# Retuned start-up loading and transposes, convolution work split, variance pairing on GpSimd, and final reload of the token sums

A Trainium2 kernel in raw Bass, reviewed for correctness before it was run.

## The reference

~~~python
import jax, jax.numpy as jnp
from jax import lax
import numpy as np
D_MODEL = 1024
BATCH = 1
SEQ = 256
DEPTH = 2
CONV_DIM = D_MODEL // 2
CONV_WIDTH = 31
POOL_WINDOWS = (2, 4, 8, 16)
N_POOL_GROUPS = len(POOL_WINDOWS)
POOL_DIM = D_MODEL // 2
POOL_GROUP_DIM = POOL_DIM // N_POOL_GROUPS
POOL_GROUP_OUT = D_MODEL // N_POOL_GROUPS
IN_SPLITS = (CONV_DIM, 2 * CONV_DIM, 2 * CONV_DIM + POOL_DIM, 2 * CONV_DIM + POOL_DIM + D_MODEL)
IN_COLS = 2 * CONV_DIM + POOL_DIM + 2 * D_MODEL
D_FF = 2816
N_EXPERTS = 8
TOP_K = 2
D_FF_EXPERT = 3584
RMS_EPS = 1e-6
LN_EPS = 1e-5
kernel_name = "hybrid_conv_pool_gated_moe_trunk"
def rms_norm(x, g):
    xf = x.astype(jnp.float32)
    y = xf * lax.rsqrt(jnp.mean(xf * xf, axis=-1, keepdims=True) + RMS_EPS)
    return (y * g.astype(jnp.float32)).astype(x.dtype)
def layer_norm(x, g, b):
    xf = x.astype(jnp.float32)
    mu = jnp.mean(xf, axis=-1, keepdims=True)
    xc = xf - mu
    var = jnp.mean(xc * xc, axis=-1, keepdims=True)
    y = xc * lax.rsqrt(var + LN_EPS) * g.astype(jnp.float32) + b.astype(jnp.float32)
    return y.astype(x.dtype)
def swiglu(h, w_gate, w_up, w_down):
    return (jax.nn.silu(h @ w_gate) * (h @ w_up)) @ w_down
def conformer_conv(a, b, dw, dw_b, ln_g, ln_b, w_conv_out):
    u = a * jax.nn.sigmoid(b)
    u = lax.conv_general_dilated(
        u, dw[:, None, :].astype(u.dtype), window_strides=(1,),
        padding=[(CONV_WIDTH - 1, 0)],
        dimension_numbers=("NWC", "WIO", "NWC"),
        feature_group_count=u.shape[-1]) + dw_b
    u = jax.nn.silu(layer_norm(u, ln_g, ln_b))
    return u @ w_conv_out
def multiscale_pool(p, w_pool, pool_scale):
    B, S, _ = p.shape
    pf = p.astype(jnp.float32).reshape(B, S, N_POOL_GROUPS, POOL_GROUP_DIM)
    cs = jnp.cumsum(pf, axis=1)
    pos = jnp.arange(S, dtype=jnp.int32)
    deltas = []
    for g, w in enumerate(POOL_WINDOWS):
        csg = cs[:, :, g]
        prev = jnp.pad(csg, ((0, 0), (w, 0), (0, 0)))[:, :S]
        count = jnp.minimum(pos + 1, w).astype(jnp.float32)[:, None]
        deltas.append((csg - prev) / count - pf[:, :, g])
    d = jnp.stack(deltas, axis=2).astype(p.dtype)
    y = jnp.einsum("bsgc,gco->bsgo", d, w_pool).reshape(B, S, D_MODEL)
    return y * pool_scale
def hybrid_mixer(h, w_in, conv_dw, conv_dw_b, conv_ln_g, conv_ln_b, w_conv_out,
                 w_pool, pool_scale, w_out):
    proj = h @ w_in
    a, b, p, gc, gp = jnp.split(proj, IN_SPLITS, axis=-1)
    yc = conformer_conv(a, b, conv_dw, conv_dw_b, conv_ln_g, conv_ln_b, w_conv_out)
    yp = multiscale_pool(p, w_pool, pool_scale)
    merged = jax.nn.sigmoid(gc) * yc + jax.nn.sigmoid(gp) * yp
    return merged @ w_out
def moe_ffn(h, router_w, w_gate, w_up, w_down):
    B, S, D = h.shape
    t = h.reshape(B * S, D)
    logits = (t @ router_w).astype(jnp.float32)
    top_v, top_i = lax.top_k(logits, TOP_K)
    top_p = jax.nn.softmax(top_v, axis=-1)
    comb = jnp.sum(jax.nn.one_hot(top_i, N_EXPERTS, dtype=jnp.float32) * top_p[..., None],
                   axis=1).astype(h.dtype)
    y = jnp.zeros_like(t)
    for e in range(N_EXPERTS):
        y = y + comb[:, e:e + 1] * swiglu(t, w_gate[e], w_up[e], w_down[e])
    return y.reshape(B, S, D)
def setup_inputs(seed: int = 0) -> dict:
    key = jax.random.key(seed)
    ks = iter(jax.random.split(key, 32))
    n_dense = (DEPTH + 1) // 2
    n_moe = DEPTH // 2
    f32 = jnp.float32
    def nrm(shape, scale):
        return jax.random.normal(next(ks), shape, f32) * scale
    def gain(shape):
        return 1.0 + 0.02 * jax.random.normal(next(ks), shape, f32)
    return {
        "x": nrm((BATCH, SEQ, D_MODEL), 1.0),
        "mix_norm": gain((DEPTH, D_MODEL)),
        "w_in": nrm((DEPTH, D_MODEL, IN_COLS), D_MODEL ** -0.5),
        "conv_dw": nrm((DEPTH, CONV_WIDTH, CONV_DIM), CONV_WIDTH ** -0.5),
        "conv_dw_b": nrm((DEPTH, CONV_DIM), 0.02),
        "conv_ln_g": gain((DEPTH, CONV_DIM)),
        "conv_ln_b": nrm((DEPTH, CONV_DIM), 0.02),
        "w_conv_out": nrm((DEPTH, CONV_DIM, D_MODEL), CONV_DIM ** -0.5),
        "w_pool": nrm((DEPTH, N_POOL_GROUPS, POOL_GROUP_DIM, POOL_GROUP_OUT), POOL_GROUP_DIM ** -0.5),
        "pool_scale": gain((DEPTH, D_MODEL)),
        "w_out": nrm((DEPTH, D_MODEL, D_MODEL), D_MODEL ** -0.5),
        "ffn_norm": gain((DEPTH, D_MODEL)),
        "dense_w_gate": nrm((n_dense, D_MODEL, D_FF), D_MODEL ** -0.5),
        "dense_w_up": nrm((n_dense, D_MODEL, D_FF), D_MODEL ** -0.5),
        "dense_w_down": nrm((n_dense, D_FF, D_MODEL), D_FF ** -0.5),
        "router_w": nrm((n_moe, D_MODEL, N_EXPERTS), D_MODEL ** -0.5),
        "moe_w_gate": nrm((n_moe, N_EXPERTS, D_MODEL, D_FF_EXPERT), D_MODEL ** -0.5),
        "moe_w_up": nrm((n_moe, N_EXPERTS, D_MODEL, D_FF_EXPERT), D_MODEL ** -0.5),
        "moe_w_down": nrm((n_moe, N_EXPERTS, D_FF_EXPERT, D_MODEL), D_FF_EXPERT ** -0.5),
        "final_norm": gain((D_MODEL,)),
    }
def reference(x, mix_norm, w_in, conv_dw, conv_dw_b, conv_ln_g, conv_ln_b, w_conv_out,
              w_pool, pool_scale, w_out, ffn_norm, dense_w_gate, dense_w_up, dense_w_down,
              router_w, moe_w_gate, moe_w_up, moe_w_down, final_norm):
    for layer in range(DEPTH):
        h = rms_norm(x, mix_norm[layer])
        x = x + hybrid_mixer(h, w_in[layer], conv_dw[layer], conv_dw_b[layer],
                             conv_ln_g[layer], conv_ln_b[layer], w_conv_out[layer],
                             w_pool[layer], pool_scale[layer], w_out[layer])
        h = rms_norm(x, ffn_norm[layer])
        i = layer // 2
        if layer % 2 == 0:
            x = x + swiglu(h, dense_w_gate[i], dense_w_up[i], dense_w_down[i])
        else:
            x = x + moe_ffn(h, router_w[i], moe_w_gate[i], moe_w_up[i], moe_w_down[i])
    return rms_norm(x, final_norm)
_drawn_inputs = setup_inputs
def setup_inputs(seed=0):
    import zlib
    import numpy as np
    out = dict(_drawn_inputs(seed))
    spreads = {}
    factors = {}
    for name, (base, spread) in spreads.items():
        noise = np.random.default_rng([zlib.crc32(name.encode()), seed]).standard_normal(out[name].shape)
        drawn = base * np.exp(spread * noise) if base else spread * noise
        out[name] = __import__('jax').numpy.asarray(drawn.astype(out[name].dtype))
    for name, factor in factors.items():
        out[name] = (out[name] * factor).astype(out[name].dtype)
    return out
~~~

## The kernel before

This version passed the check below.

Parts that the change does not touch are left out, as marked.

~~~python
from contextlib import ExitStack
import numpy as np
import concourse.bass as bass
from concourse import mybir
ALU = mybir.AluOpType
ACT = mybir.ActivationFunctionType
AX_X = mybir.AxisListType.X
F32 = mybir.dt.float32
F32R = mybir.dt.float32r
I32 = mybir.dt.int32
P = 128
UNIT = 2048
RAW = 7
RMS_EPS, LN_EPS = 1e-6, 1e-5
SPLIT = 3
OVER = 3
TABLE = 1 + 8 + OVER + 1
NOWHERE = -1000.0
class Seen:
    def __init__(self, per_item):
        self.per_item, self.n, self.item = per_item, {}, None
    def at(self, sem, n):
# ... lines 23 to 27 left out
def trunk_kernel(nc, x, mix_norm, w_in, conv_dw, conv_dw_b, conv_ln_g, conv_ln_b, w_conv_out, w_pool, pool_scale,
                 w_out, ffn_norm, dense_w_gate, dense_w_up, dense_w_down, router_w, moe_w_gate, moe_w_up,
                 moe_w_down, final_norm, out):
    _, S, D = x.shape
    L = w_in.shape[0]
    TAPS, CD = conv_dw.shape[1:]
    GROUPS, GD, GO = w_pool.shape[1:]
    FD = dense_w_gate.shape[2]
    E, _, FE = moe_w_gate.shape[1:]
    TB = S // P
    KD = D // P
    CC = CD // P
    N = 512
    PAD = TAPS - 1
    WINDOWS = (2, 4, 8, 16)
    REACH = max(WINDOWS)
    PRODS = 6
    SHARED = 13
    PRODUCTS = [(1, j) for j in range(TAPS)] + [(3, j) for j in range(SHARED)]
    DVE_TAPS = [(0, j) for j in range(TAPS)]
    for j in range(TAPS):
        DVE_TAPS.append((2, j))
        while len(DVE_TAPS) - TAPS - (j + 1) < (j + 1) * (TAPS - SHARED) // TAPS:
            DVE_TAPS.append((3, SHARED + len(DVE_TAPS) - TAPS - (j + 1)))
    assert sorted(PRODUCTS + DVE_TAPS) == [(c, j) for c in range(4) for j in range(TAPS)]
    ADDS, PRODUCT_USED, first_of, last_add = [], [0] * len(PRODUCTS), {}, {}
    for n, (c, j) in enumerate(PRODUCTS):
# ... lines 55 to 62 left out
    CONV_STEPS = len(DVE_TAPS) + 3
    FC = FE // N
    DC = FD // N
# ... lines 66 to 76 left out
    GATES = 3 * CD
# ... lines 78 to 96 left out
    MIXER = 2 * 7 + 1 + 2 + 4
    STREAM = mixer_units(0) + dense_units() + mixer_units(1)
    U0 = len(STREAM)
    UI = FC * 6
# ... lines 101 to 111 left out
    PER_ITEM = dict(hi_ready=UI, lo_ready=UI, unit_used=UI, silu_ready=FC, act_ready=FC,
# ... lines 113 to 115 left out
    PLACES = RAW + 3
    OFTEN = {p: turn for turn, first in ((0, 0), (4, 4)) for p in (first, first + 9, first + 17, first + 25, first + 34)}
# ... lines 118 to 122 left out
    FIRST, PIECES = 2, 4
# ... lines 124 to 140 left out
    FIRST_TURN = [0, 1, 2] * 2 + [0, 1, 2, 3] * 9
    TURN = [0, 1, 2, 3] * 4 + [0, 1, 2] * 2 + [0, 1, 2, 3] * 5
# ... lines 143 to 159 left out
    xn_rows = nc.dram_tensor("xn_rows", [S, D], F32).ap()
    sums = nc.dram_tensor("sums", [S + P, D], F32).ap()
    with ExitStack() as ctx:
        def sb(name, shape, dt=F32):
            return ctx.enter_context(nc.sbuf_tensor(name, shape, dt))
        def sem(name):
            return ctx.enter_context(nc.semaphore(name))
# ... lines 167 to 235 left out
        SLOT_ROW, MINUS_SLOT_ROW, NEXT_SHARE, SHARE = (small[:, i:i + 1] for i in range(8, 12))
# ... lines 237 to 252 left out
        w_lo = [w_lo_3[:, i, :] for i in range(SPLIT)] + [hT_lo[:, :, :].rearrange("p k s -> p (k s)")]
        place = [raw[:, i, :] for i in range(RAW)]
        place += [mix[:, 0:UNIT], gates[:, 1, :, :].rearrange("p a d -> p (a d)"), work[:, :, :].rearrange("p b d -> p (b d)")]
        bank = [ctx.enter_context(nc.psum_tensor(f"bank{i}", [P, N], F32)) for i in range(8)]
        piece_landed = [sem(f"piece_landed{i}") for i in range(FIRST * PIECES)]
        raw_landed = [sem(f"raw_landed{i}") for i in range(PLACES)]
        hi_ready, lo_ready, unit_used = sem("hi_ready"), sem("lo_ready"), sem("unit_used")
        x_landed = [sem(f"x_landed{h}") for h in range(2)]
        vecs_landed, late_landed = sem("vecs_landed"), sem("late_landed")
        taps_landed, rw_landed = sem("taps_landed"), sem("rw_landed")
        gain_landed, consts_ready, pool_step = sem("gain_landed"), sem("consts_ready"), sem("pool_step")
        vecT_done, vecs_ready = sem("vecT_done"), sem("vecs_ready")
        tapsT_done, taps_ready = sem("tapsT_done"), sem("taps_ready")
        gained, right_ready, left_ready, out_stored = sem("gained"), sem("right_ready"), sem("left_ready"), sem("out_stored")
        gate_passed, item_step = sem("gate_passed"), sem("item_step")
        sumsq_ready, meansq_ready, rstd_ready = sem("sumsq_ready"), sem("meansq_ready"), sem("rstd_ready")
        first_xT_done = sem("first_xT_done")
        xT_done, hT_hi_ready, hT_ready = sem("xT_done"), sem("hT_hi_ready"), sem("hT_ready")
        x_ready, dve_step = sem("x_ready"), sem("dve_step")
        left_done = sem("left_done")
        sig_ready, u_ready, p_ready = sem("sig_ready"), sem("u_ready"), sem("p_ready")
        gates_ready, gate_p_scaled = sem("gates_ready"), sem("gate_p_scaled")
        uT_done, uT_ready, conv_step = sem("uT_done"), sem("uT_ready"), sem("conv_step")
        prod_ready, prod_added = sem("prod_ready"), sem("prod_added")
        pooled_done, dT_hi_ready, dT_ready = sem("pooled_done"), sem("dT_hi_ready"), sem("dT_ready")
        mean_done, centred, centred_sq, var_done = sem("mean_done"), sem("centred"), sem("centred_sq"), sem("var_done")
        std_ready, normed, silu_conv = sem("std_ready"), sem("normed"), sem("silu_conv")
        cT_ready = sem("cT_ready")
        yp_merged, yc_gated, merged_ready = sem("yp_merged"), sem("yc_gated"), sem("merged_ready")
        silu_ready, act_ready = sem("silu_ready"), sem("act_ready")
        actT_landed, actT_hi, actT_ready = sem("actT_landed"), sem("actT_hi"), sem("actT_ready")
        rw_hi_ready, rw_ready, xn_hi_ready = sem("rw_hi_ready"), sem("rw_ready"), sem("xn_hi_ready")
        gate_copied, gate_gathered = sem("gate_copied"), sem("gate_gathered")
# ... lines 286 to 296 left out
        class MixerBanks:
            def __init__(self, low, high, x0, x1):
                self.low, self.high, self.x = low, high, x0 + x1
                self.u = x0
# ... lines 301 to 308 left out
        class DenseBanks:
            def __init__(self, low, high, x0, x1):
                self.low, self.high, self.x = low, high, x0 + x1
                self.out = (x0, x1)
# ... lines 313 to 315 left out
        DENSE = DenseBanks(*MIX0.following())
        MIX1 = MixerBanks(*DENSE.following())
        R_LOW, R_HIGH, R_X0, R_X1 = MIX1.following()
        R_X = R_X0 + R_X1
        LOGITS_T, LOGITS, RANK, TOTAL = R_HIGH[0], R_HIGH[1], 3, R_HIGH[1]
        FIRST_TURNED = (6, 7, 2, 3)
        assert R_LOW == (0, 1) and R_HIGH == (4, 5) and set(R_X) == {2, 3, 6, 7}
        def paired_blocks(banks):
            return lambda k: bank[banks[k // 2]][:, (k % 2) * S:(k % 2 + 1) * S]
        def spread_blocks(k):
            return bank[(MIX0.x + MIX0.high + MIX0.x[:2])[k]][:, 0:S]
        mT_hi = lambda k: (dT_hi, cT_hi)[k // 4][:, (k % 4) * S:(k % 4 + 1) * S]
        mT_lo = lambda k: (dT_lo, cT_lo)[k // 4][:, (k % 4) * S:(k % 4 + 1) * S]
        V_MIX, V_FFN, V_CB, V_LG, V_LB = 0, 16, 32, 40, 48
        EARLY_ROWS, LATE_ROWS = 16, 40
        block = ctx.enter_context(nc.Block())
        @block.sync
        def _(sp):
            seen = Seen(PER_ITEM)
            def load(n, unit):
                blocks, width, source = unit[:3]
                slot, _, before = where(n, seen.item is not None)
                if before is not None:
                    sp.wait_ge(lo_ready, seen.at(lo_ready, pieces(before + 1)))
                elif slot >= RAW:
                    sp.wait_ge(unit_used, U0 - 2)
                dst = place[slot][:, 0:blocks * width].rearrange("p (k n) -> p k n", k=blocks)
                if isinstance(source, tuple):
                    half = width // 2
                    sp.dma_start(dst[:, :, 0:half], source[0]()).then_inc(raw_landed[slot], 16)
                    sp.dma_start(dst[:, :, half:], source[1]()).then_inc(raw_landed[slot], 16)
                elif len(unit) == 4:
                    dst = dst.rearrange("p k (s n) -> p k s n", s=unit[3])
                    for i in range(unit[3]):
                        sp.dma_start(dst[:, :, i, :], source()[:, :, i, :]).then_inc(raw_landed[slot], 16)
                else:
                    sp.dma_start(dst, source()).then_inc(raw_landed[slot], 16)
            def load_pieces(n, unit):
                dst = place[n][:, :].rearrange("p (k s n) -> p k s n", k=PIECES, s=unit[3])
                for k in range(PIECES):
                    sp.dma_start(dst[:, k, :, :], unit[2]()[:, k, :, :]).then_inc(piece_landed[PIECES * n + k], 16)
            def load_x(h):
                half = slice(h * N, (h + 1) * N)
                sp.dma_start(xs[:, :, half], x[0].rearrange("(b p) d -> p b d", p=P)[:, :, half]).then_inc(x_landed[h], 16)
            for n in range(FIRST):
                load_x(n)
                load_pieces(n, STREAM[n])
            for n, unit in enumerate(STREAM[FIRST:], FIRST):
                load(n, unit)
            for j, unit in enumerate(item_units(0)):
                load(U0 + j, unit)
            with sp.Fori(1, E) as i:
                seen.item = i
                for j, unit in enumerate(item_units(i)):
                    load(U0 + j, unit)
            seen.item = None
            sp.wait_ge(tables_ready, 1)
            n_items = sp.value_load(items[0:1, 0:1], min_val=E, max_val=E + OVER)
            with sp.If(n_items > E):
                with sp.Fori(E, n_items) as i:
                    seen.item = i
                    e = sp.value_load(items[0:1, bass.ds(i - (E - 1), 1)], min_val=0, max_val=E - 1)
                    for j, unit in enumerate(item_units(e)):
                        load(U0 + j, unit)
            sp.wait_ge(scattered, n_items * 16)
            for b in range(TB):
                sp.dma_start(xs[:, b, :], sums[b * P:(b + 1) * P, :]).then_inc(sums_landed, 16)
            for b in range(TB):
                sp.wait_ge(left_ready, b + 1)
                sp.dma_start(out[0, b * P:(b + 1) * P, 0:N], xs[:, b, 0:N]).then_inc(out_stored, 16)
            sp.wait_ge(out_stored, 16 * 2 * TB)
            sp.wait_ge(last_stored, 16)
        def run_items(eng, seen, unit, item):
            base = dict(seen.n)
# ... lines 390 to 407 left out
        def _(pool):
# ... lines 409 to 459 left out
            for l in range(L):
                for c, first, n, before_this in ADDS:
                    pool.wait_ge(prod_ready, len(PRODUCTS) * l + n + 1)
                    if before_this:
                        pool.wait_ge(prod_added, len(ADDS) * l + before_this)
                    part = conv[:, c, :] if first is None else tap_prod[:, (len(PRODUCTS) * l + first) % PRODS, :]
                    pool.tensor_tensor(conv[:, c, :], part, tap_prod[:, (len(PRODUCTS) * l + n) % PRODS, :],
                                       ALU.add).then_inc(prod_added, 1)
                pool.wait_ge(gain_landed, seen.next(gain_landed, 16))
                pool.wait_ge(gates_ready, seen.next(gates_ready, 2 * TB))
                for h in range(2):
                    for b in range(TB):
                        pool.wait_ge(gates_ready, seen.next(gates_ready))
                        part = gate_p[:, b, h * N:(h + 1) * N]
                        pool.tensor_tensor(part, part, row_gain[:, h * N:(h + 1) * N], ALU.mult).then_inc(gate_p_scaled, 1)
# ... lines 475 to 479 left out
            for b in range(TB):
                pool.tensor_scalar(xn[b], xs[:, b, :], small[:, 6 + b:7 + b], None, ALU.mult).then_inc(xn_ready, 1)
            def gate_opened():
                pool.tensor_tensor(small[:, 15:16], small[:, 14:15], small[:, 14:15], ALU.add).then_inc(gate_passed, 1)
# ... lines 484 to 486 left out
            def item(i):
# ... lines 488 to 490 left out
                pool.indirect_dma_start(sums, bass.IndirectOffsetOnAxis(ap=current_row[:, 0:1], axis=0), y_rows, None,
                                        bounds_check=S + P - 1, compute_op=ALU.add).then_inc(scattered, 16)
                pool.wait_ge(gate_passed, seen.next(gate_passed, 2))
                pool.wait_ge(index_ready, seen.next(index_ready))
# ... lines 495 to 503 left out
            gate_opened()
            pool.wait_ge(gate_passed, seen.at(gate_passed, 2))
            pool.wait_ge(scattered, seen.at(scattered, 0))
            gate_opened()
            pool.indirect_dma_start(y_rows, None, sums[0:S, :], bass.IndirectOffsetOnAxis(ap=current_row[:, 0:1], axis=0),
                                    bounds_check=S - 1, oob_is_err=False).then_inc(last_base_landed, 16)
            seen.item = None
            inverse_root()
            pool.wait_ge(left_ready, TB)
            pool.wait_ge(right_ready, TB)
            inverse_root()
            pool.wait_ge(out_stored, 16 * 2 * TB)
            pool.wait_ge(last_ready, 2)
            pool.indirect_dma_start(out[0], bass.IndirectOffsetOnAxis(ap=current_row[:, 0:1], axis=0), y_rows, None,
                                    bounds_check=S - 1, oob_is_err=False).then_inc(last_stored, 16)
        @block.scalar
        def _(act):
            seen = Seen(PER_ITEM)
            unit = [0]
            def split_to(n):
                while unit[0] < n:
# ... lines 525 to 532 left out
                    width = unit_width(u)
                    act.activation(w_hi[split_place(u, seen.item is not None)][:, 0:width], place[slot][:, 0:width], ACT.Copy).then_inc(hi_ready, 1)
                    unit[0] += 1
            def rstd(b):
                return small[:, 6 + b:7 + b]
            def sum_of_squares(b):
                act.activation(junk, xs[:, b, :], ACT.Square, accum_out=small[:, b:b + 1]).then_inc(sumsq_ready, 1)
                act.wait_ge(sumsq_ready, seen.next(sumsq_ready))
            def operand_block(k, dst, gain, block_of):
                scale = 1.0 if gain is None else vecs[:, gain + k:gain + k + 1]
                act.activation(dst(k), block_of(k), ACT.Copy, scale=scale).then_inc(hT_hi_ready, 1)
            def operand(h, dst, gain, banks):
                for k in range(4 * h, 4 * h + 4):
# ... lines 546 to 549 left out
            prods = [0]
            def tap_products(l, n):
                while prods[0] < len(PRODUCTS) * l + n:
                    c, j = PRODUCTS[prods[0] - len(PRODUCTS) * l]
# ... lines 554 to 566 left out
            def normed_input(U, gain, banks, before_gates=False):
# ... lines 568 to 571 left out
                sum_of_squares(0)
                operand(1, hT_of, gain, banks)
                sum_of_squares(1)
                split_to(U + 4)
                if before_gates:
                    act.activation(small[:, 15:16], small[:, 13:14], ACT.Sigmoid)
            def first_input():
                act.wait_ge(consts_ready, 1)
                act.activation(small[:, 15:16], small[:, 13:14], ACT.Sigmoid)
                for k in range(KD):
                    part = slice((k % PIECES) * N, (k % PIECES + 1) * N)
                    act.wait_ge(piece_landed[k], 16)
                    act.activation(w_hi[k // PIECES][:, part], place[k // PIECES][:, part], ACT.Copy).then_inc(hi_ready, 1)
                    if k == 0:
                        act.wait_ge(vecs_ready, 1)
                    act.wait_ge(first_xT_done, k + 1)
                    operand_block(k, hT_of, V_MIX, spread_blocks)
                    if k == PIECES:
                        sum_of_squares(0)
                unit[0] = FIRST
                split_to(3)
                sum_of_squares(1)
                for i in range(L):
                    act.wait_ge(tapsT_done, i + 1)
                    if i == 0:
                        act.activation(vecs[:, EARLY_ROWS:], bank[MIX0.x[2]][:, P:P + LATE_ROWS], ACT.Copy).then_inc(taps_ready, 1)
                    act.activation(taps[:, i, :], bank[MIX0.x[2 + i]][:, 0:TAPS * CC], ACT.Copy).then_inc(taps_ready, 1)
                act.wait_ge(taps_ready, L + 1)
            def mixer(l, U, M):
# ... lines 601 to 638 left out
                split_to(U + 12)
                tap_products(l, 36)
                gate_half(U + 10, 2, M.low)
                split_to(U + 13)
                tap_products(l, 40)
                split_to(U + 14)
                tap_products(l, 43)
                act.wait_ge(unit_used, seen.at(unit_used, U + 12))
                for b in range(TB):
                    act.activation(tokP[:, b, :], bank[M.high[b]][:, :], ACT.Copy, scale=rstd(b)).then_inc(p_ready, 1)
                tap_products(l, 44)
                split_to(U + 15)
                split_to(U + 16)
                for i in range(2):
                    act.wait_ge(centred, seen.next(centred))
                    act.activation(sq[:, 2 * i * S:2 * (i + 1) * S], work[:, 0, 2 * i * S:2 * (i + 1) * S],
                                   ACT.Square).then_inc(centred_sq, 1)
                for i in range(2):
                    act.wait_ge(pooled_done, seen.next(pooled_done))
                    act.activation(dT_hi[:, 2 * i * S:2 * (i + 1) * S], bank[M.pooled[i]][:, :], ACT.Copy).then_inc(dT_hi_ready, 1)
                act.wait_ge(var_done, seen.next(var_done))
                act.activation(ln_std[:, :], bank[M.var][:, 0:S], ACT.Sqrt, bias=small[:, 13:14]).then_inc(std_ready, 1)
                for c in range(CC):
                    if c % 2 == 0:
# ... lines 663 to 673 left out
                row = pool_scale[l + 1:l + 2, :] if l + 1 < L else final_norm.rearrange("(a d) -> a d", a=1)
                act.dma_start(row_gain[:, :], row.to_broadcast([P, D])).then_inc(gain_landed, 16)
            def silu_of_gate(c, g, width):
                act.wait_ge(unit_used, seen.at(unit_used, g + 2))
# ... lines 678 to 680 left out
                    act.activation(tokA[:, b, 0:width], bank[DENSE.low[b]][:, 0:width], ACT.Silu, scale=rstd(b)).then_inc(silu_ready, 1)
            def hidden_hi(n, dst):
                for b in range(TB):
                    act.wait_ge(actT_landed, seen.next(actT_landed))
                    act.activation(dst[:, b, 0:n, :], bank[DENSE.high[b]][:, 0:n * P].rearrange("p (f t) -> p f t", f=n),
                                   ACT.Copy).then_inc(actT_hi, 1)
            rows = 0
            act.dma_start(vec_rows[0:EARLY_ROWS, :], mix_norm.rearrange("l (k p) -> (l k) p", p=P)).then_inc(vecs_landed, 16)
            for v, per in ((ffn_norm, KD), (conv_dw_b, CC), (conv_ln_g, CC), (conv_ln_b, CC)):
                act.dma_start(late_rows[rows:rows + L * per, :], v.rearrange("l (k p) -> (l k) p", p=P)).then_inc(late_landed, 16)
                rows += L * per
            assert rows == LATE_ROWS
            for l in range(L):
                act.dma_start(tap_rows[0:TAPS * CC, l, :], conv_dw[l].rearrange("j (c p) -> (j c) p", p=P)).then_inc(taps_landed, 16)
            mixer(0, 0, MIX0)
            U = MIXER
            normed_input(U, V_FFN, DENSE.x)
            act.wait_ge(rstd_ready, seen.next(rstd_ready))
            for c in range(DC + 1):
                g = U + max(0, 6 * c - 2)
# ... lines 701 to 716 left out
            act.wait_ge(rstd_ready, seen.next(rstd_ready))
            act.activation(xn_hi[1], xs[:, 1, :], ACT.Copy, scale=rstd(1)).then_inc(xn_hi_ready, 1)
            act.wait_ge(logits_done, 1)
            act.activation(logits_T[0:2 * E, :], bank[LOGITS_T][0:2 * E, 0:S], ACT.Copy).then_inc(logits_copied, 1)
# ... lines 721 to 724 left out
            for b in range(TB):
                act.dma_start(sums[b * P:(b + 1) * P, :], xs[:, b, :]).then_inc(x_stored, 16)
            def first_hi():
                for k in range(KD):
# ... lines 729 to 740 left out
            def rows_of_item():
                act.wait_ge(unit_used, seen.at(unit_used, U0))
                act.wait_ge(current_ready, seen.next(current_ready))
                if seen.item is not None:
                    act.wait_ge(scattered, seen.at(scattered, 0))
                for h in range(2):
                    rows = xs[:, 0, h * N:(h + 1) * N] if seen.item is None else bank[4 + h][:, :]
                    act.activation(y_rows[:, h * N:(h + 1) * N], rows, ACT.Copy, scale=SHARE).then_inc(y_scaled, 1)
            def item_hidden_hi(slot=0):
                act.wait_ge(actT_landed, seen.next(actT_landed))
# ... lines 751 to 787 left out
            seen.item = None
            act.wait_ge(sums_landed, 16 * TB)
            for b in range(TB):
                act.activation((y_hi, y_lo)[b][:, :], xs[:, b, :], ACT.Square, accum_out=small[:, b:b + 1]).then_inc(sumsq_ready, 1)
            act.wait_ge(rstd_ready, seen.next(rstd_ready))
            act.wait_ge(gained, TB)
# ... lines 794 to 805 left out
        def _(dve):
# ... lines 807 to 825 left out
            def mean_squares():
                dve.wait_ge(sumsq_ready, seen.next(sumsq_ready, TB))
                dve.tensor_scalar(small[:, 2:4], small[:, 0:2], 1.0 / D, RMS_EPS, ALU.mult, ALU.add).then_inc(meansq_ready, 1)
            def operand_block(k, hi, lo, gain, block_of):
                scale = 1.0 if gain is None else vecs[:, gain + k:gain + k + 1]
                dve.scalar_tensor_tensor(lo(k), block_of(k), scale, hi(k).bitcast(F32), ALU.mult, ALU.subtract).then_inc(hT_ready, 1)
            def operand(h, hi, lo, gain, banks):
                for k in range(4 * h, 4 * h + 4):
                    if k % 2 == 0:
                        dve.wait_ge(hT_hi_ready, seen.next(hT_hi_ready, 2))
                    operand_block(k, hi, lo, gain, paired_blocks(banks))
            hT_of, hT_rest = (lambda k: hT_hi[:, k, :]), (lambda k: hT_lo[:, k, :])
# ... lines 838 to 875 left out
            def normed_input(U, gain, banks, x_left, x_right, operand_first=False):
# ... lines 877 to 882 left out
                else:
# ... lines 884 to 886 left out
                    split_to(U + 3)
                operand(1, hT_of, hT_rest, gain, banks)
                mean_squares()
                split_to(U + (3 if operand_first else 4))
            def first_input():
                dve.wait_ge(vecT_done, 1)
                dve.tensor_copy(vecs[:, 0:EARLY_ROWS], bank[MIX0.low[0]][:, 0:EARLY_ROWS]).then_inc(vecs_ready, 1)
                dve.wait_ge(vecs_ready, 1)
                for k in range(KD):
                    part = slice((k % PIECES) * N, (k % PIECES + 1) * N)
                    dve.wait_ge(hi_ready, k + 1)
                    dve.tensor_tensor(w_lo[k // PIECES][:, part], place[k // PIECES][:, part],
                                      w_hi[k // PIECES][:, part].bitcast(F32), ALU.subtract).then_inc(lo_ready, 1)
                    dve.wait_ge(hT_hi_ready, seen.next(hT_hi_ready))
                    operand_block(k, hT_of, hT_rest, V_MIX, spread_blocks)
                unit[0] = FIRST
                split_to(3)
                mean_squares()
            def mixer(l, U, M, x_left=None, x_right=None):
                if l:
                    normed_input(U, V_MIX + KD * l, M.x, x_left, x_right, operand_first=True)
                else:
                    first_input()
                dve.wait_ge(rstd_ready, seen.next(rstd_ready))
                def u_rows(i, banks):
                    dve.wait_ge(unit_used, seen.at(unit_used, U + 2 + 2 * i))
                    for b in range(TB):
# ... lines 914 to 916 left out
                done = [0]
                def conv_taps(n):
                    while done[0] < n:
                        c, j = DVE_TAPS[done[0]]
                        conv_tap(l, c, j, M)
                        if j == TAPS - 1 and c != 3:
                            join_sums(l, c, M)
                        done[0] += 1
                u_rows(0, M.low)
                split_to(U + 5)
                dve.wait_ge(uT_ready, seen.next(uT_ready))
                dve.wait_ge(taps_ready, L + 1)
                conv_taps(8)
                split_to(U + 6)
                u_rows(1, M.high)
                conv_taps(13)
                split_to(U + 7)
                conv_taps(21)
                split_to(U + 8)
                conv_taps(29)
                split_to(U + 9)
                conv_taps(31)
                dve.wait_ge(uT_ready, seen.next(uT_ready))
                conv_taps(37)
                for i in range(4):
                    split_to(U + 10 + i)
# ... lines 943 to 1002 left out
            U = MIXER
# ... lines 1004 to 1025 left out
            V = MIXER + 33
# ... lines 1027 to 1046 left out
            LG = r(T1)
# ... lines 1048 to 1095 left out
            N_OVER, HAS, SHIFT, INDEX = range(4)
# ... lines 1097 to 1149 left out
            def item(i):
# ... lines 1151 to 1155 left out
                for c in range(FC):
# ... lines 1157 to 1160 left out
                    if c == 2 + first:
                        dve.wait_ge(scattered, seen.next(scattered, 16))
                        dve.tensor_copy(SHARE, NEXT_SHARE)
                        dve.tensor_copy(current_row[:, 0:1], next_rows[:, 0:1]).then_inc(current_ready, 1)
# ... lines 1165 to 1188 left out
            dve.wait_ge(gain_landed, 16 * (L + 1))
            dve.wait_ge(sums_landed, 16 * TB)
            for b in range(TB):
                dve.tensor_tensor(tokA[:, b, :], xs[:, b, N:], row_gain[:, N:], ALU.mult).then_inc(gained, 1)
            mean_squares()
            dve.wait_ge(rstd_ready, seen.next(rstd_ready))
# ... lines 1195 to 1215 left out
        def _(pe):
# ... lines 1217 to 1221 left out
            def slab(U, a_hi, a_lo, banks, fresh=None, amid=None, between=None):
                for j in range(2):
# ... lines 1224 to 1236 left out
                    if j == 0 and between is not None:
                        between()
            def rows(U, units, a_hi, a_lo, dst, start, stop, between=None):
                for j in range(units):
                    pe.wait_ge(lo_ready, seen.at(lo_ready, pieces(U + j + 1)))
# ... lines 1242 to 1265 left out
            def transpose_half(source, banks, h):
                for k in range(4 * h, 4 * h + 4):
                    for b in range(TB):
                        last = nc.tensor.transpose(bank[banks[k // 2]][:, (k % 2) * S + b * P:(k % 2) * S + (b + 1) * P],
                                                   source[:, b, k * P:(k + 1) * P], ident[:, :])
                    if k % 2:
                        last.then_inc(xT_done, 1)
            def transpose_x(banks, h):
                pe.wait_ge(x_ready, seen.next(x_ready, TB))
                transpose_half(xs, banks, h)
            def transpose_loaded(h):
                pe.wait_ge(x_landed[h], 16)
                for k in range(4 * h, 4 * h + 4):
                    for b in range(TB):
                        last = nc.tensor.transpose(spread_blocks(k)[:, b * P:(b + 1) * P], xs[:, b, k * P:(k + 1) * P], ident[:, :])
                    last.then_inc(first_xT_done, 1)
            def transpose_u(i, banks):
                pe.wait_ge(u_ready, seen.next(u_ready, TB))
                for c in (2 * i, 2 * i + 1):
                    for b in range(TB):
                        last = nc.tensor.transpose(bank[banks[i]][:, (c % 2) * S + b * P:(c % 2) * S + (b + 1) * P],
                                                   tokA[:, b, c * P:(c + 1) * P], ident[:, :])
                last.then_inc(uT_done, 1)
# ... lines 1289 to 1301 left out
            def first_slab(banks):
                for k in range(KD):
                    j, kk = divmod(k, PIECES)
                    s, w = split_place(j), slice(kk * N, (kk + 1) * N)
                    pe.wait_ge(hT_ready, seen.next(hT_ready))
                    pe.wait_ge(lo_ready, k + 1)
                    for b, dst in enumerate(banks):
                        t = slice(b * P, (b + 1) * P)
                        last = product(dst, hT_hi[:, k, t], hT_lo[:, k, t], w_hi[s][:, w], w_lo[s][:, w], k == 0, k == KD - 1)
                    if kk == PIECES - 1:
                        last.then_inc(unit_used, 1)
                    if k == 1:
                        transpose_loaded(1)
                    if k == 5:
                        turn_vectors()
            def mixer(l, U, M, x_right, next_left):
                low, high = whole(M.low), whole(M.high)
                if l:
                    slab(U, hT_hi, hT_lo, low, fresh=hT_ready, amid=x_right)
                else:
                    first_slab(low)
                slab(U + 2, hT_hi, hT_lo, high, amid=lambda: transpose_u(0, M.u))
                slab(U + 4, hT_hi, hT_lo, low, amid=lambda: transpose_u(1, M.u))
                slab(U + 6, hT_hi, hT_lo, high)
# ... lines 1326 to 1329 left out
                def statistics():
                    for c in range(CC):
                        if c == 1:
                            pe.wait_ge(prod_added, len(ADDS) * l + last_add[c])
                        else:
                            pe.wait_ge(conv_step, CONV_STEPS * l + {0: TAPS + 1, 2: CONV_STEPS - 1, 3: CONV_STEPS}[c])
                        last = nc.tensor.matmul(bank[M.mean][:, 0:S], mean_w[:, :], conv[:, c, :], start=c == 0, stop=c == CC - 1)
                    last.then_inc(mean_done, 1)
                    pool_windows(M.pooled)
                    for c in range(CC):
                        if c % 2 == 0:
                            pe.wait_ge(centred_sq, seen.next(centred_sq))
                        last = nc.tensor.matmul(bank[M.var][:, 0:S], mean_w[:, :], sq[:, c * S:(c + 1) * S], start=c == 0, stop=c == CC - 1)
                    last.then_inc(var_done, 1)
                pe.wait_ge(gates_ready, seen.next(gates_ready, TB))
                slab(U + 12, hT_hi, hT_lo, low, between=statistics)
                pe.wait_ge(lo_ready, seen.at(lo_ready, pieces(U + 15)))
                pe.wait_ge(dT_ready, seen.next(dT_ready, 2))
                s = split_place(U + 14)
# ... lines 1349 to 1374 left out
            hidden = lambda t: (lambda f, b: t[:, b, f, :])
            def idle_products(n):
                for _ in range(n):
                    nc.tensor.matmul(bank[MIX0.high[1]][:, 0:P], ident[:, :], ident[:, :], start=True, stop=True)
            IDENT_STEPS = 2
            pe.wait_ge(pool_step, IDENT_STEPS)
            idle_products(5)
            pe.wait_ge(vecs_landed, 16)
            nc.tensor.transpose(bank[MIX0.low[0]][:, 0:EARLY_ROWS], vec_rows[0:EARLY_ROWS, :],
                                ident[0:EARLY_ROWS, 0:EARLY_ROWS]).then_inc(vecT_done, 1)
            idle_products(3)
            transpose_loaded(0)
            idle_products(2)
            def turn_vectors():
                pe.wait_ge(late_landed, 16 * 4)
                nc.tensor.transpose(bank[MIX0.x[2]][:, P:P + LATE_ROWS], late_rows[0:LATE_ROWS, :], ident[0:LATE_ROWS, 0:LATE_ROWS])
                pe.wait_ge(taps_landed, 16 * L)
                for i in range(L):
                    nc.tensor.transpose(bank[MIX0.x[2 + i]][:, 0:124], tap_rows[0:124, i, :], ident[0:124, 0:124]).then_inc(tapsT_done, 1)
            mixer(0, 0, MIX0, None, lambda: transpose_x(DENSE.x, 0))
            U = MIXER
# ... lines 1396 to 1430 left out
            MASK = 4
# ... lines 1432 to 1444 left out
            def ranks():
                pe.wait_ge(consts_ready, 3)
                pe.wait_ge(mask_ready, seen.next(mask_ready))
                nc.tensor.matmul(bank[RANK][:, 0:TB * E], before[:, :], mask.rearrange("p b e -> p (b e)"), start=True, stop=False)
                nc.tensor.matmul(bank[RANK][:, E:2 * E], ones[:, :], mask[:, 0, :], start=False, stop=True).then_inc(rank_done, 1)
                nc.tensor.matmul(bank[TOTAL][:, 0:E], ones[:, :], mask[:, 0, :], start=True, stop=False)
                nc.tensor.matmul(bank[TOTAL][:, 0:E], ones[:, :], mask[:, 1, :], start=False, stop=True).then_inc(total_done, 1)
            def gate_of_all_tokens():
                for j in range(2):
# ... lines 1454 to 1549 left out
_INS = ["x", "mix_norm", "w_in", "conv_dw", "conv_dw_b", "conv_ln_g", "conv_ln_b", "w_conv_out", "w_pool", "pool_scale",
        "w_out", "ffn_norm", "dense_w_gate", "dense_w_up", "dense_w_down", "router_w", "moe_w_gate", "moe_w_up",
        "moe_w_down", "final_norm"]
_OUTS = [((1, 256, 1024), "float32")]
def kernel(**inputs):
# ... lines 1555 to 1560 left out
    for name in _INS:
        a = _np.ascontiguousarray(inputs[name])
        arrays[f"in_{name}_dram"] = a
        args.append(nc.dram_tensor(f"in_{name}_dram", a.shape, _mybir.dt.from_np(a.dtype), kind="ExternalInput").ap())
    for i, (shape, dtype) in enumerate(_OUTS):
        dt = _mybir.dt.from_np(_np.dtype(dtype))
        args.append(nc.dram_tensor(f"out_{i}_dram", shape, dt, kind="ExternalOutput").ap())
# ... lines 1568 to 1571 left out
~~~

## The change

The change shortens the kernel's start by loading `x` in quarters interleaved with the weight pieces, transposing each quarter when it lands, and moving the late vector and tap loads to the sync queue. One more tap of channel block 3 moves from VectorE to the ScalarE/GpSimd product path, and layer 0 forms the second half of `u` earlier. GpSimd adds the squared deviations in pairs so that TensorE needs two variance matmuls instead of four. The final reload of `sums` into `xs` is issued by GpSimd, which already waits for the scatters.

~~~diff
--- before.py
+++ after.py
@@ -41,9 +41,9 @@
     PAD = TAPS - 1
     WINDOWS = (2, 4, 8, 16)
     REACH = max(WINDOWS)
     PRODS = 6
-    SHARED = 13
+    SHARED = 14
     PRODUCTS = [(1, j) for j in range(TAPS)] + [(3, j) for j in range(SHARED)]
     DVE_TAPS = [(0, j) for j in range(TAPS)]
     for j in range(TAPS):
         DVE_TAPS.append((2, j))
@@ -256,9 +256,9 @@
         bank = [ctx.enter_context(nc.psum_tensor(f"bank{i}", [P, N], F32)) for i in range(8)]
         piece_landed = [sem(f"piece_landed{i}") for i in range(FIRST * PIECES)]
         raw_landed = [sem(f"raw_landed{i}") for i in range(PLACES)]
         hi_ready, lo_ready, unit_used = sem("hi_ready"), sem("lo_ready"), sem("unit_used")
-        x_landed = [sem(f"x_landed{h}") for h in range(2)]
+        x_landed = [sem(f"x_landed{q}") for q in range(4)]
         vecs_landed, late_landed = sem("vecs_landed"), sem("late_landed")
         taps_landed, rw_landed = sem("taps_landed"), sem("rw_landed")
         gain_landed, consts_ready, pool_step = sem("gain_landed"), sem("consts_ready"), sem("pool_step")
         vecT_done, vecs_ready = sem("vecT_done"), sem("vecs_ready")
@@ -275,8 +275,9 @@
         uT_done, uT_ready, conv_step = sem("uT_done"), sem("uT_ready"), sem("conv_step")
         prod_ready, prod_added = sem("prod_ready"), sem("prod_added")
         pooled_done, dT_hi_ready, dT_ready = sem("pooled_done"), sem("dT_hi_ready"), sem("dT_ready")
         mean_done, centred, centred_sq, var_done = sem("mean_done"), sem("centred"), sem("centred_sq"), sem("var_done")
+        sq_paired = sem("sq_paired")
         std_ready, normed, silu_conv = sem("std_ready"), sem("normed"), sem("silu_conv")
         cT_ready = sem("cT_ready")
         yp_merged, yc_gated, merged_ready = sem("yp_merged"), sem("yc_gated"), sem("merged_ready")
         silu_ready, act_ready = sem("silu_ready"), sem("act_ready")
@@ -349,18 +350,26 @@
                     for i in range(unit[3]):
                         sp.dma_start(dst[:, :, i, :], source()[:, :, i, :]).then_inc(raw_landed[slot], 16)
                 else:
                     sp.dma_start(dst, source()).then_inc(raw_landed[slot], 16)
-            def load_pieces(n, unit):
-                dst = place[n][:, :].rearrange("p (k s n) -> p k s n", k=PIECES, s=unit[3])
-                for k in range(PIECES):
-                    sp.dma_start(dst[:, k, :, :], unit[2]()[:, k, :, :]).then_inc(piece_landed[PIECES * n + k], 16)
-            def load_x(h):
-                half = slice(h * N, (h + 1) * N)
-                sp.dma_start(xs[:, :, half], x[0].rearrange("(b p) d -> p b d", p=P)[:, :, half]).then_inc(x_landed[h], 16)
-            for n in range(FIRST):
-                load_x(n)
-                load_pieces(n, STREAM[n])
+            def load_piece(k):
+                n, part = divmod(k, PIECES)
+                dst = place[n][:, :].rearrange("p (k s n) -> p k s n", k=PIECES, s=2)
+                sp.dma_start(dst[:, part, :, :], STREAM[n][2]()[:, part, :, :]).then_inc(piece_landed[k], 16)
+            def load_x(q):
+                part = slice(q * S, (q + 1) * S)
+                sp.dma_start(xs[:, :, part], x[0].rearrange("(b p) d -> p b d", p=P)[:, :, part]).then_inc(x_landed[q], 16)
+            for q in range(4):
+                load_x(q)
+                load_piece(2 * q)
+                load_piece(2 * q + 1)
+            row = 0
+            for v, per in ((ffn_norm, KD), (conv_dw_b, CC), (conv_ln_g, CC), (conv_ln_b, CC)):
+                sp.dma_start(late_rows[row:row + L * per, :], v.rearrange("l (k p) -> (l k) p", p=P)).then_inc(late_landed, 16)
+                row += L * per
+            assert row == LATE_ROWS
+            for l in range(L):
+                sp.dma_start(tap_rows[0:TAPS * CC, l, :], conv_dw[l].rearrange("j (c p) -> (j c) p", p=P)).then_inc(taps_landed, 16)
             for n, unit in enumerate(STREAM[FIRST:], FIRST):
                 load(n, unit)
             for j, unit in enumerate(item_units(0)):
                 load(U0 + j, unit)
@@ -376,11 +385,8 @@
                     seen.item = i
                     e = sp.value_load(items[0:1, bass.ds(i - (E - 1), 1)], min_val=0, max_val=E - 1)
                     for j, unit in enumerate(item_units(e)):
                         load(U0 + j, unit)
-            sp.wait_ge(scattered, n_items * 16)
-            for b in range(TB):
-                sp.dma_start(xs[:, b, :], sums[b * P:(b + 1) * P, :]).then_inc(sums_landed, 16)
             for b in range(TB):
                 sp.wait_ge(left_ready, b + 1)
                 sp.dma_start(out[0, b * P:(b + 1) * P, 0:N], xs[:, b, 0:N]).then_inc(out_stored, 16)
             sp.wait_ge(out_stored, 16 * 2 * TB)
@@ -464,8 +470,12 @@
                         pool.wait_ge(prod_added, len(ADDS) * l + before_this)
                     part = conv[:, c, :] if first is None else tap_prod[:, (len(PRODUCTS) * l + first) % PRODS, :]
                     pool.tensor_tensor(conv[:, c, :], part, tap_prod[:, (len(PRODUCTS) * l + n) % PRODS, :],
                                        ALU.add).then_inc(prod_added, 1)
+                for i in range(2):
+                    pool.wait_ge(centred_sq, seen.next(centred_sq))
+                    pair_of = sq[:, 2 * i * S:(2 * i + 1) * S]
+                    pool.tensor_tensor(pair_of, pair_of, sq[:, (2 * i + 1) * S:(2 * i + 2) * S], ALU.add).then_inc(sq_paired, 1)
                 pool.wait_ge(gain_landed, seen.next(gain_landed, 16))
                 pool.wait_ge(gates_ready, seen.next(gates_ready, 2 * TB))
                 for h in range(2):
                     for b in range(TB):
@@ -506,8 +516,10 @@
             pool.wait_ge(scattered, seen.at(scattered, 0))
             gate_opened()
             pool.indirect_dma_start(y_rows, None, sums[0:S, :], bass.IndirectOffsetOnAxis(ap=current_row[:, 0:1], axis=0),
                                     bounds_check=S - 1, oob_is_err=False).then_inc(last_base_landed, 16)
+            for b in range(TB):
+                pool.dma_start(xs[:, b, :], sums[b * P:(b + 1) * P, :]).then_inc(sums_landed, 16)
             seen.item = None
             inverse_root()
             pool.wait_ge(left_ready, TB)
             pool.wait_ge(right_ready, TB)
@@ -577,17 +589,24 @@
                     act.activation(small[:, 15:16], small[:, 13:14], ACT.Sigmoid)
             def first_input():
                 act.wait_ge(consts_ready, 1)
                 act.activation(small[:, 15:16], small[:, 13:14], ACT.Sigmoid)
-                for k in range(KD):
+                def block(k):
+                    act.wait_ge(first_xT_done, k + 1)
+                    operand_block(k, hT_of, V_MIX, spread_blocks)
+                def piece(k):
                     part = slice((k % PIECES) * N, (k % PIECES + 1) * N)
                     act.wait_ge(piece_landed[k], 16)
                     act.activation(w_hi[k // PIECES][:, part], place[k // PIECES][:, part], ACT.Copy).then_inc(hi_ready, 1)
-                    if k == 0:
-                        act.wait_ge(vecs_ready, 1)
-                    act.wait_ge(first_xT_done, k + 1)
-                    operand_block(k, hT_of, V_MIX, spread_blocks)
-                    if k == PIECES:
+                act.wait_ge(vecs_ready, 1)
+                for k in range(2):
+                    block(k)
+                    piece(k)
+                for k in range(2, KD):
+                    piece(k)
+                    block(k)
+                    if k == 5:
+                        act.wait_ge(x_landed[3], 16)
                         sum_of_squares(0)
                 unit[0] = FIRST
                 split_to(3)
                 sum_of_squares(1)
@@ -645,9 +664,9 @@
                 tap_products(l, 43)
                 act.wait_ge(unit_used, seen.at(unit_used, U + 12))
                 for b in range(TB):
                     act.activation(tokP[:, b, :], bank[M.high[b]][:, :], ACT.Copy, scale=rstd(b)).then_inc(p_ready, 1)
-                tap_products(l, 44)
+                tap_products(l, 45)
                 split_to(U + 15)
                 split_to(U + 16)
                 for i in range(2):
                     act.wait_ge(centred, seen.next(centred))
@@ -683,16 +702,9 @@
                 for b in range(TB):
                     act.wait_ge(actT_landed, seen.next(actT_landed))
                     act.activation(dst[:, b, 0:n, :], bank[DENSE.high[b]][:, 0:n * P].rearrange("p (f t) -> p f t", f=n),
                                    ACT.Copy).then_inc(actT_hi, 1)
-            rows = 0
             act.dma_start(vec_rows[0:EARLY_ROWS, :], mix_norm.rearrange("l (k p) -> (l k) p", p=P)).then_inc(vecs_landed, 16)
-            for v, per in ((ffn_norm, KD), (conv_dw_b, CC), (conv_ln_g, CC), (conv_ln_b, CC)):
-                act.dma_start(late_rows[rows:rows + L * per, :], v.rearrange("l (k p) -> (l k) p", p=P)).then_inc(late_landed, 16)
-                rows += L * per
-            assert rows == LATE_ROWS
-            for l in range(L):
-                act.dma_start(tap_rows[0:TAPS * CC, l, :], conv_dw[l].rearrange("j (c p) -> (j c) p", p=P)).then_inc(taps_landed, 16)
             mixer(0, 0, MIX0)
             U = MIXER
             normed_input(U, V_FFN, DENSE.x)
             act.wait_ge(rstd_ready, seen.next(rstd_ready))
@@ -891,15 +903,22 @@
             def first_input():
                 dve.wait_ge(vecT_done, 1)
                 dve.tensor_copy(vecs[:, 0:EARLY_ROWS], bank[MIX0.low[0]][:, 0:EARLY_ROWS]).then_inc(vecs_ready, 1)
                 dve.wait_ge(vecs_ready, 1)
-                for k in range(KD):
+                def block(k):
+                    dve.wait_ge(hT_hi_ready, seen.next(hT_hi_ready))
+                    operand_block(k, hT_of, hT_rest, V_MIX, spread_blocks)
+                def piece(k):
                     part = slice((k % PIECES) * N, (k % PIECES + 1) * N)
                     dve.wait_ge(hi_ready, k + 1)
                     dve.tensor_tensor(w_lo[k // PIECES][:, part], place[k // PIECES][:, part],
                                       w_hi[k // PIECES][:, part].bitcast(F32), ALU.subtract).then_inc(lo_ready, 1)
-                    dve.wait_ge(hT_hi_ready, seen.next(hT_hi_ready))
-                    operand_block(k, hT_of, hT_rest, V_MIX, spread_blocks)
+                for k in range(2):
+                    block(k)
+                    piece(k)
+                for k in range(2, KD):
+                    piece(k)
+                    block(k)
                 unit[0] = FIRST
                 split_to(3)
                 mean_squares()
             def mixer(l, U, M, x_left=None, x_right=None):
@@ -925,11 +944,16 @@
                 u_rows(0, M.low)
                 split_to(U + 5)
                 dve.wait_ge(uT_ready, seen.next(uT_ready))
                 dve.wait_ge(taps_ready, L + 1)
-                conv_taps(8)
-                split_to(U + 6)
-                u_rows(1, M.high)
+                if l:
+                    conv_taps(8)
+                    split_to(U + 6)
+                    u_rows(1, M.high)
+                else:
+                    conv_taps(12)
+                    u_rows(1, M.high)
+                    split_to(U + 6)
                 conv_taps(13)
                 split_to(U + 7)
                 conv_taps(21)
                 split_to(U + 8)
@@ -1272,11 +1296,11 @@
                         last.then_inc(xT_done, 1)
             def transpose_x(banks, h):
                 pe.wait_ge(x_ready, seen.next(x_ready, TB))
                 transpose_half(xs, banks, h)
-            def transpose_loaded(h):
-                pe.wait_ge(x_landed[h], 16)
-                for k in range(4 * h, 4 * h + 4):
+            def transpose_loaded(q):
+                pe.wait_ge(x_landed[q], 16)
+                for k in range(2 * q, 2 * q + 2):
                     for b in range(TB):
                         last = nc.tensor.transpose(spread_blocks(k)[:, b * P:(b + 1) * P], xs[:, b, k * P:(k + 1) * P], ident[:, :])
                     last.then_inc(first_xT_done, 1)
             def transpose_u(i, banks):
@@ -1309,11 +1333,11 @@
                         t = slice(b * P, (b + 1) * P)
                         last = product(dst, hT_hi[:, k, t], hT_lo[:, k, t], w_hi[s][:, w], w_lo[s][:, w], k == 0, k == KD - 1)
                     if kk == PIECES - 1:
                         last.then_inc(unit_used, 1)
-                    if k == 1:
-                        transpose_loaded(1)
-                    if k == 5:
+                    if k in (0, 1, 3):
+                        transpose_loaded((k + 3) // 2)
+                    if k == 6:
                         turn_vectors()
             def mixer(l, U, M, x_right, next_left):
                 low, high = whole(M.low), whole(M.high)
                 if l:
@@ -1335,12 +1359,11 @@
                             pe.wait_ge(conv_step, CONV_STEPS * l + {0: TAPS + 1, 2: CONV_STEPS - 1, 3: CONV_STEPS}[c])
                         last = nc.tensor.matmul(bank[M.mean][:, 0:S], mean_w[:, :], conv[:, c, :], start=c == 0, stop=c == CC - 1)
                     last.then_inc(mean_done, 1)
                     pool_windows(M.pooled)
-                    for c in range(CC):
-                        if c % 2 == 0:
-                            pe.wait_ge(centred_sq, seen.next(centred_sq))
-                        last = nc.tensor.matmul(bank[M.var][:, 0:S], mean_w[:, :], sq[:, c * S:(c + 1) * S], start=c == 0, stop=c == CC - 1)
+                    for c in (0, 2):
+                        pe.wait_ge(sq_paired, seen.next(sq_paired))
+                        last = nc.tensor.matmul(bank[M.var][:, 0:S], mean_w[:, :], sq[:, c * S:(c + 1) * S], start=c == 0, stop=c == 2)
                     last.then_inc(var_done, 1)
                 pe.wait_ge(gates_ready, seen.next(gates_ready, TB))
                 slab(U + 12, hT_hi, hT_lo, low, between=statistics)
                 pe.wait_ge(lo_ready, seen.at(lo_ready, pieces(U + 15)))
@@ -1381,11 +1404,10 @@
             idle_products(5)
             pe.wait_ge(vecs_landed, 16)
             nc.tensor.transpose(bank[MIX0.low[0]][:, 0:EARLY_ROWS], vec_rows[0:EARLY_ROWS, :],
                                 ident[0:EARLY_ROWS, 0:EARLY_ROWS]).then_inc(vecT_done, 1)
-            idle_products(3)
             transpose_loaded(0)
-            idle_products(2)
+            idle_products(4)
             def turn_vectors():
                 pe.wait_ge(late_landed, 16 * 4)
                 nc.tensor.transpose(bank[MIX0.x[2]][:, P:P + LATE_ROWS], late_rows[0:LATE_ROWS, :], ident[0:LATE_ROWS, 0:LATE_ROWS])
                 pe.wait_ge(taps_landed, 16 * L)
~~~

## The check

The check is the build for the chip, then a run in the instruction-level simulator with its race detector on. The run must end, and the outputs must be finite and agree with the reference within bounds. The ways it can end:

A. it passes
B. a data race: two accesses to the same memory (SBUF, PSUM or DRAM) that nothing orders, a PSUM bank conflict among them
C. a semaphore race: a wait that different increments can meet, or an increment or clear that is not ordered with a wait and can change what the wait sees
D. deadlock or hang: instructions wait on each other for ever, whether the build finds the cycle, the simulator stops, or the run times out
E. NaN or inf turns up in an output or on the way
F. wrong values: finite, but they differ from the reference by more than the check allows
G. a read of memory that was never written or still holds another tile's data, or an access out of bounds
H. the build refuses the kernel: no space, an operand or instruction that the hardware rules do not allow, or a check of the builder such as low-precision accumulation
I. the chip stops the program with an error

## The review, before the run

**Start-up chain.** PE transposes quarter 0, then quarters 1, 2 and 3 after slab steps k=0, 1 and 3, because `(k + 3) // 2` gives 1, 2, 3. `first_xT_done` therefore reaches 2, 4, 6, 8.
- ACT's `block(2)` needs 3, which needs PE step 0. Step 0 needs only `hT_ready` 1 and `lo_ready` 1, and both come from block 0 and piece 0.
- Block 4 needs step 1, and block 6 needs step 3 (four blocks, four pieces). No cycle exists.
- ACT and DVE use the same block/piece order, so `hi_ready` k+1 and the hT counts still name the right item.

**PSUM reuse at start-up.** `spread_blocks` gives blocks 6 and 7 the banks of blocks 0 and 1. `transpose_loaded(3)` runs after PE has waited for `hT_ready` 4. DVE has then finished blocks 0 to 3, and ACT finished before DVE.
- `turn_vectors` at k=6 overwrites the banks of blocks 2 and 3 after `hT_ready` 7. ACT and DVE may still be reading block 7, which is in another bank.
- `idle_products(4)` writes `MIX0.high[1]` before block 5 is transposed there, on the same engine.
- The Trainium skill's PSUM page makes a shared bank and quadrant an error even at different columns. No such overlap appears here.

**`x` quarters.** S=256, so four slices cover D=1024, and quarter q holds blocks 2q and 2q+1. `sum_of_squares(0)` reads all of row block 0. At k=5 ACT has `first_xT_done` 6, which covers quarters 0 to 2, and it waits directly on `x_landed[3]`.

**Moved loads.** `late_landed` gets 4×16 and `taps_landed` gets L×16, and PE waits for exactly these totals. The loads had no prior wait before and have none now. `load_piece` fixes `s=2`; this fits an a/b pair of 256-column halves in a 512-column piece.

**Variance pairing.** ACT writes two S-wide blocks per `centred_sq`. GpSimd adds the odd block into the even one and increments `sq_paired`. PE reads offsets 0 and 2S with `start=c == 0, stop=c == 2`.
- The second ACT write and the first GpSimd add touch disjoint columns.
- Layer 1's write of `sq` follows `var_done`, hence both PE's and GpSimd's reads.
- The in-place add stays within each partition, so no GpSimd core reads another core's output.
- `mean_w` multiplies both `conv` and `sq` without a bitcast, and GpSimd already writes `conv` in the same way. The dtype is therefore no new case.
- The GpSimd wait stands before the `gates_ready` loop. This matters because `statistics` runs inside `slab(U + 12)`, whose gates come later. Placed after that loop, the wait would have deadlocked.

**SHARED = 14.** There are 45 products and 48 + 31 = 79 DVE taps, so CONV_STEPS is 82 = 79 + 3. The last two taps remain (2,30) then (3,30). Successive c=3 taps still have a c=2 tap between them. The ring index uses `len(PRODUCTS) * l + n`, and `tap_products(l, 45)` emits them all.

**Layer 0 DVE order.** `u_rows(1)` needs `unit_used` U+4, so lo pieces only up to unit U+3. The earlier `split_to(U + 5)` covers that, so delaying `split_to(U + 6)` does not block it.

**Final reload.** GpSimd waits for `scattered` before its own gather from `sums`, and the new DMAs follow that gather. This is the completion wait that the skill's DMA page requires for a dependent read. Both consumers wait for 16·TB. SP now waits only for `left_ready`, which follows `sums_landed` through the final arithmetic.

**Least trust.** The unseen tail of DVE's `conv_taps` checkpoints and `conv_tap` itself deserve least trust. A literal 80, or a parity assumption on SHARED, would break. The neighbouring totals `len(PRODUCTS)`, `len(ADDS)` and `CONV_STEPS` come from list lengths, so this is likely a small risk. The change adds three semaphores.

Chances: A 84%, B 4%, C 1%, D 4%, E 0.5%, F 2%, G 1%, H 3%, I 0.5%.
Forecast: A

## The result

The version passed the check. It also gave the right result on a Trainium2 chip.

## Which parts matter

Each of these was run through the same check:

- the change without its part at lines 353 to 468 (from `def load_pieces(n, unit):`) of the kernel before: deadlocked ("DeadlockException: Deadlock detected! / simulate(): machine quiescent with 29 timeline(s) still parked — deadlock: /   core 0 I-1001: parked on DeviceAcquire { device: Engine { engine: Pool, component: WAIT_STAGE }, role: OTHER, parts: DeviceParts { mask: 65535, mode: 0 } }")
- the change without its part at lines 510 to 589 (from `seen.item = None`) of the kernel before: failed with a data race ("RaceCondition: Single-core race (core 0) / READ(xs) without proper synchronization with prior op WRITE(xs) that updates x_landed3 to 16, but this READ only waited on x_landed3 >= 0. The prior op is SDMA packets on HWDGE queue of SP (qSPDynamicHW) engines 0,1,2,3,4,5,6,7,8,9,10,11,12,13,14,15 (#9 on engine 0). / Prior Instruction I-61 :  SP DMACopy out=[dt.float32@xs_set+768:[[2048, 128], [1024, 2], [1, 256]]] in=[dt.float32@in_x_dram_set+768:[[1024, 128], [131072, 2], [1, 256]]] queue=qSPDynamicHW mode=Copy oob_is_err=True cce_op=AluOpType.bypass single_")
- the change without its part at lines 1313 to 1387 (from `if k == 1:`) of the kernel before: deadlocked ("DeadlockException: Deadlock detected! / simulate(): machine quiescent with 21 timeline(s) still parked — deadlock: /   core 0 I-1002: parked on SemWait { wait: SyncWait { sync_type: semaphore, id: 143, ant_name: Some("meansq_ready"), wait_mode: sem_ge_imm, wait_value: Some(1), wait_reg: None }, receive_overhead_ns: 35 }")

## Why

The version holds because, as far as the printed code shows, the data of each shortened or moved step is still covered by a wait. Three runs, each with one part of the change left out, show parts of this. Each leaves out several edits together, so it can point at one wait only where the tool text or the code order does.

**`x` in quarters.** PE waits `pe.wait_ge(x_landed[q], 16)` before it transposes blocks 2q and 2q+1. `(k + 3) // 2` for k in 0, 1, 3 gives quarters 1, 2, 3, so `first_xT_done` reaches 8.
- Step k=4 needs `hT_ready` 5. That needs block 4, which is transposed after k=1, so every transpose stands earlier in PE's code than the step that consumes it.
- With the PE part left out, only `if k == 1: transpose_loaded(1)` remains. Quarters 2 and 3 are never transposed, and the run deadlocked.
- By code order, PE reaches k=4 and waits for `hT_ready` 5. DVE's block 4 waits for `hT_hi_ready` 5, and ACT's block 4 waits for `first_xT_done` 5, which only PE could supply. The printed wait on `meansq_ready` is downstream: DVE's `mean_squares()` stands after its loop.

**Matching producer.** With the part that holds SP's loads and GpSimd's pair adds left out, `load_x` fills only `x_landed[0]` and `x_landed[1]`. The run deadlocked.
- In PE's code the first wait that cannot be met is `x_landed[2]`, after k=1.
- The same part also removes the late vector loads and the increments of `sq_paired`, so this run does not test those separately.

**Sum of squares.** At k=5 ACT has `first_xT_done` 6, which covers quarters 0 to 2 only, while `sum_of_squares(0)` reads the whole row block. The line `act.wait_ge(x_landed[3], 16)` closes the gap. With that part left out, the check reported a race on `xs`, where the read "only waited on x_landed3 >= 0". That run also put the sum back at k=4, but neither k=4 nor k=5 follows any other wait that covers quarter 3, so the run and the code together show that the wait is needed. It ended there, so the missing `sums` reload in the same part was not exercised.

**Bank reuse at start-up.** Blocks 6 and 7 take the banks of blocks 0 and 1. Their transposes follow PE's wait for `hT_ready` 4, so both readers are done. `turn_vectors()` at k=6 takes the banks of blocks 2 and 3 after `hT_ready` 7. Moving quarter 3's transpose before the first step would have lost that ordering (not run).

**Variance pairs.** ACT increments `centred_sq` once per pair. GpSimd waits for it, adds in place and increments `sq_paired`, and PE waits for one increment before each matmul. The matmul flags changed with the loop: `stop=c == 2`. Layer 1 cannot overwrite `sq` early, because ACT waits for `var_done` before it goes on. Keeping four matmuls over half-summed data would count the odd blocks twice (the run without the PE part keeps the four matmuls but stops before it reaches them). The GpSimd adds stand before its gate waits. After them they would probably close a cycle through `slab(U + 12, ..., between=statistics)` (not run, and ACT's last gate half is not printed).

**Tap split.** 31 + 14 gives 45 products, and 31 + 31 + 17 gives 79 DVE taps. The literal moves with it in `tap_products(l, 45)`. The printed totals (`len(PRODUCTS)`, `len(ADDS)`, `CONV_STEPS`) come from list lengths, the intermediate checkpoints such as `tap_products(l, 43)` and `conv_taps(37)` stay literals, and an assert checks that every tap occurs once.

**Final reload.** GpSimd issues it after `pool.wait_ge(scattered, seen.at(scattered, 0))`, the wait that already guarded its own gather from `sums`. The helper that computes the count is not printed, but the race detector reported nothing here.

The evidence does not settle how the reordered layer 0 taps, the tap split or the moved reload would fail on their own. It also does not show whether the change saves time.

## On a chip

A simulator pass does not by itself show that the relaxed overlaps hold on silicon: the Trainium skill's GPSIMD page says that consecutive Pool instructions are no barrier between its cores, and the new in-place adds are safe there because each stays within its own partitions and columns (the code). This version also gave the right result on a Trainium2 chip; nothing shown gives its timing.

## The review in hindsight

The forecast of A was right. The step that decided it was counting the quarters through PE, ACT and DVE: `first_xT_done` reaching 2, 4, 6, 8, and block 4 needing PE's step 1, which does not need block 4. The run without the PE part deadlocked, as that chain implies.

The review also noticed that at k=5 the transposes cover quarters 0 to 2 while `sum_of_squares(0)` reads all of row block 0, and that ACT "waits directly on `x_landed[3]`". The run without the part that holds this wait reported a race on `xs` that names exactly that semaphore.

The totals for `late_landed` and `taps_landed`, the variance flags and the 45 and 79 tap counts were worked out from the code and agree with the pass. The statement that the `sq` adds placed after the gate loop "would have deadlocked" rests on ACT's last gate half, which is not printed, and no run tried it. That does not affect the verdict.

## What to carry to other kernels

When a load is cut into smaller pieces with one semaphore each, list every reader of the whole buffer: a reader that was covered by a wait on a coarse piece may now miss the last fine piece, as the run without the `x_landed[3]` wait showed. Change the producer, the relay and the consumer together, because leaving the loading part or the transposing part in its old form deadlocked. When work is interleaved in an in-order engine, check that each producer step stands before the first step of that engine that depends on it.
